# A change to a kernel

A Trainium2 kernel in Tile for eight cores. Each change is traced through the code before it is run; then its result is given, and at the end why.

## The inputs

From the reference program:

~~~python
D_MODEL = 1024
BATCH = 1
SEQ = 256
DEPTH = 1
GRID_W = 64
D_MIX = D_MODEL
D_CONV = D_MIX // 2
D_ATTN = D_MIX - D_CONV
HEAD_DIM = 64
N_HEADS = D_ATTN // HEAD_DIM
CONV_WIDTH = 31
NA_ROWS = 8
NA_COLS = 16
D_FF = -(-8 * D_MODEL // (3 * 256)) * 256
D_IN = 2 * D_CONV + 3 * D_ATTN
EPS = 1e-6
DEPTH_2 = 2
CHUNK = 64
ATTN_WIDTH = D_MODEL // 2
ATTN_HEADS = ATTN_WIDTH // HEAD_DIM
ROPE_DIM = HEAD_DIM // 4
ROPE_THETA = 500000.0
IDX_HEADS = 4
IDX_DIM = 64
IDX_SCALE = (IDX_DIM ** -0.5) * (IDX_HEADS ** -0.5)
TOPK_MAX = 256
QBLOCK = 64
CONV_WIDTH_2 = D_MODEL // 2
CONV_GROUPS = 8
CONV_K = 3
N_BRANCH = 2
MLP_HIDDEN = 4 * D_MODEL
PROJ_SIZES = (ATTN_WIDTH, ATTN_WIDTH, ATTN_WIDTH, IDX_HEADS * IDX_DIM, IDX_DIM, IDX_HEADS,
              CONV_WIDTH_2, CONV_WIDTH_2, CONV_WIDTH_2, N_BRANCH * D_MODEL)
IN_COLS = sum(PROJ_SIZES)
_drawn_inputs = setup_float32
def setup_float32(seed=0):
    out = dict(first_inputs(seed))
    for name, value in second_inputs(seed + 1).items():
        if name != "x":
            out[name + "_2"] = value
    return out
def setup_float32(seed=0):
    import zlib
    import numpy as np
    out = dict(_drawn_inputs(seed))
    spreads = {}
    factors = {'q_norm_g': 5.871,
     'k_norm_g': 7.095,
     'conv_ln_g': 2.86,
     'conv_ln_b': 3.057,
     'norm_final_2': 23.686,
     'rpb': 7.03,
     'norm2_g': 4.217,
     'norm_mix_2': 3.178,
     'norm_mlp_2': 9.408}
    for name, (base, spread) in spreads.items():
        noise = np.random.default_rng([zlib.crc32(name.encode()), seed]).standard_normal(out[name].shape)
        drawn = base * np.exp(spread * noise) if base else spread * noise
        out[name] = __import__('jax').numpy.asarray(drawn.astype(out[name].dtype))
    for name, factor in factors.items():
        out[name] = (out[name] * factor).astype(out[name].dtype)
    return out
def setup_inputs():
    return {k: jnp.asarray(v).astype(jnp.bfloat16) for k, v in setup_float32(0).items()}
~~~

## The kernel

This version passes the check below. Parts that the changes do not touch are left out, as marked.

~~~python
import numpy as np
import ml_dtypes
from concourse import mybir
import concourse.bass as bass
BF = mybir.dt.bfloat16
HF = mybir.dt.float16
F32 = mybir.dt.float32
ACT = mybir.ActivationFunctionType
ALU = mybir.AluOpType
AX = mybir.AxisListType
ENG = mybir.EngineType
G = [list(range(8))]
R8 = ("core_a", "core_b", "hbm")
EPS = 1e-6
NEG = -1e30
DEPTH = 3
def input_shard_spec():
    return {
        "rpb": (None, R8, None, None),
        "dw_kernel": (None, None, R8),
        "dw_bias": (None, R8),
        "conv_w_2": (None, None, R8),
        "w_gate": (None, None, R8),
        "w_up": (None, None, R8),
        "w_down": (None, R8, None),
        "w_mlp_up_2": (None, None, R8),
        "w_mlp_down_2": (None, R8, None),
    }
def _consts():
    bf = ml_dtypes.bfloat16
    ident = np.eye(128, dtype=np.float32)
# ... lines 32 to 38 left out
    rep = np.zeros((128, 128), np.float32)
    for p in range(128):
        rep[p % 32, p] = 1.0
    perm = np.zeros((128, 16), np.float32)
# ... lines 43 to 64 left out
    return c1, c2, cf, adm.astype(bf), ocs
def kernel(tc, ins, outs):
    with tc.manual_schedule(engines={ENG.PE, ENG.Activation, ENG.DVE, ENG.SP}):
        _body(tc, ins, outs)
def _body(tc, ins, outs):
# ... lines 70 to 73 left out
    with tc.sbuf_pool(name="wp", bufs=1) as wp, tc.sbuf_pool(name="ap", bufs=1) as sp, \
            tc.psum_pool(name="ps", bufs=1) as pp:
        def T(name, shape, dt=F32, pool=sp, tag=None, bufs=1):
            return pool.tile(list(shape), dt, name=name, tag=tag or name, bufs=bufs)
        def bank(dt=F32):
            return pp.tile([128, 512 if dt == F32 else 1024], dt, name="bank", tag="bank", bufs=7)
        def xchg(pairs, kind):
            with tc.collective(replica_groups=G, shared_outs=[d for d, _ in pairs], sems=len(pairs)) as cc:
                incs = []
                for s, (dst, src) in zip(cc.sems, pairs):
                    kw = {"repeat": "R p f -> S p R f"} if kind == "ag" else {"rearrange": "R p S f -> S p R f"}
                    if kind == "mix":
                        kw = {"rearrange": "R p S f -> S p R f"} if len(src.shape) == 3 else {"repeat": "R p f -> S p R f"}
                    incs.append(cc.remote_dma_broadcast_einops(dst, src, remote_sem=s, **kw))
                for s, inc, (dst, _) in zip(cc.sems, incs, pairs):
                    cc.wait_inc(s, inc, acquire=[dst])
        mm = nc.tensor.matmul
        V_, A_, P_ = nc.vector, nc.scalar, nc.gpsimd
        wdmas = []
        def wload(out, in_):
            d = nc.sync.dma_start(out=out, in_=in_)
            if len(wdmas) >= DEPTH:
                tc.add_manual_dep(d.ins, wdmas[-DEPTH].ins.name, mybir.DependencyInfo(mybir.DependencyClass.Sync, mybir.DependencyReason.DATA), reason="throttle")
            wdmas.append(d)
# ... lines 98 to 100 left out
        dbank = pp.tile([128, 512], F32, name="dbank", tag="dbank", bufs=1)
        def warm(n):
            for _ in range(n):
                mm(dbank[:], lhsT=dum[:, 0:128], rhs=dum[:], start=True, stop=True)
# ... lines 105 to 108 left out
        A_.dma_start(out=c1[:], in_=nc.inline_tensor(c1_np, name="c1c")[:])
        A_.dma_start(out=vtA[:], in_=ins["norm1_g"][0].rearrange("(k p) -> k p", p=128))
        nc.sync.dma_start(out=xt[:, 1, :], in_=ins["x"][0, 128:256, :])
        ident, rev, ones = c1[:, 0:128], c1[:, 128:256], c1[:, 256:384]
# ... lines 113 to 121 left out
        P_.dma_start(out=vtB[0:31, :], in_=ins["dw_kernel"][0])
        P_.dma_start(out=vtB[31:32, :], in_=ins["dw_bias"][:, :])
        P_.dma_start(out=vtB[32:33, :], in_=ins["q_norm_g"][:, :])
        P_.dma_start(out=vtB[33:34, :], in_=ins["k_norm_g"][:, :])
# ... lines 126 to 142 left out
        mask01, negm, rep, perm = c2[:, 0:256], c2[:, 256:512], c2[0:32, 512:640], c2[0:16, 640:656]
# ... lines 144 to 154 left out
        oC, oS = ocs[:, 0:32], ocs[:, 32:64]
# ... lines 156 to 169 left out
        LD = {}
        def load_in(l):
            wv = ins["w_in_2"][l].rearrange("(k p) c -> p k c", p=128)
            wiq = T(f"wiq{l}", [128, 8, 324], BF, wp)
# ... lines 174 to 182 left out
            LD["in", l] = (wa, wiq, wgt)
        def load_w8(nm, key, l):
            w = T(f"{key}{l}", [128, 4, 1024], BF, wp, "w8", 6)
            v = ins[nm][l].rearrange("(k p) c -> p k c", p=128)
            for j in range(4):
                wload(w[:, j, :], v[:, j, :])
            LD[key, l] = w
        def load_up(l):
            w = T(f"up{l}", [128, 8, 512], BF, wp, "w8", 6)
            v = ins["w_mlp_up_2"][l].rearrange("(k p) c -> p k c", p=128)
            for j in range(4):
                wload(w[:, 2 * j:2 * j + 2, :], v[:, 2 * j:2 * j + 2, :])
            LD["up", l] = w
        def load_m(l):
            w = T(f"wm{l}", [128, 8, 1024], BF, wp, "w16", 2)
            v = ins["w_mix_out_2"][l].rearrange("(k p) c -> p k c", p=128)
            for j in range(8):
                wload(w[:, j, :], v[:, j, :])
            LD["m", l] = w
# ... lines 202 to 209 left out
        mhalf = T("mhalf", [128, 4])
# ... lines 211 to 213 left out
        uus = []
# ... lines 215 to 230 left out
        for t in range(2):
            b0, b1 = bank(BF), bank(BF)
            xb.append((b0, b1))
            for k in range(8):
                nc.tensor.transpose((b0 if k < 4 else b1)[:, 128 * (k % 4):128 * (k % 4) + 128], xt[:, t, 128 * k:128 * k + 128], ident)
        def xev(t, j):
            V_.tensor_tensor(h1[:, 4 * j:4 * j + 4, 128 * t:128 * t + 128], xb[t][j][:, 0:512].rearrange("p (k t) -> p k t", t=128), g1[:, 4 * j:4 * j + 4].unsqueeze(2).to_broadcast([128, 4, 128]), ALU.mult)
        xev(0, 0)
# ... lines 239 to 249 left out
        VB = T("VB", [64, 34])
# ... lines 251 to 265 left out
        for t in range(2):
            A_.activation(th[:, t, :], pz[t][:, 64:128], ACT.Tanh, scale=rx[:, 2 + t:3 + t])
            V_.tensor_scalar(as_[:, t, :], pz[t][:, 0:64], rx[:, t:t + 1], None, ALU.mult)
        for t in range(2):
            V_.scalar_tensor_tensor(u[:, t, :], th[:, t, :], 1.0, as_[:, t, :], ALU.add, ALU.mult)
        for t in range(2):
            for k in range(8):
# ... lines 273 to 288 left out
        V_.reduce_sum(s4[:], sq1[:], axis=AX.X)
        V_.tensor_scalar(s4[:], s4[:], 1.0 / 64, EPS, ALU.mult, ALU.add)
        r4 = T("r4", [128, 4])
        P_.tensor_tensor(r4[:], s4[:], mhalf[:], ALU.pow)
        gqk = T("gqk", [64, 1])
        V_.tensor_scalar(gqk[:], VB[:, 32:33], VB[:, 33:34], 0.125, ALU.mult, ALU.mult)
        for t in range(2):
            V_.tensor_scalar(vb[:, t, :], pzq[t][:, 128:192], rx[:, t:t + 1], None, ALU.mult)
        bias = T("bias", [128, 2, 256], BF)
        V_.tensor_tensor(bias[:], raw[:].rearrange("p t a b -> p t (a b)"), mask01.unsqueeze(1).to_broadcast([128, 2, 256]), ALU.mult)
        qn = T("qn", [128, 4, 64], HF)
        V_.tensor_tensor(qn[:], z4, r4[:].unsqueeze(2).to_broadcast([128, 4, 64]), ALU.mult)
        V_.tensor_tensor(bias[:], bias[:], negm.unsqueeze(1).to_broadcast([128, 2, 256]), ALU.add)
        yc = T("yc", [64, 8, 32], HF)
        A_.activation(yc[:].rearrange("p s t -> p (s t)"), pc[0:64, 0:256], ACT.Identity, bias=dwb, scale=0.5)
        convr = T("convr", [64, 8, 32], HF)
        xchg([(convr[:], yc[:])], "a2a")
        bq = [bank(HF), bank(HF)]
        for t in range(2):
# ... lines 308 to 310 left out
        kT = T("kT", [64, 256], HF)
        V_.tensor_scalar(qT[:], bq[0][0:64, 0:256], gqk[:], None, ALU.mult)
        A_.copy(kT[:], bq[1][0:64, 0:256])
        X = T("X0", [128, 8, 32], F32, sp, "X", 2)
        VC = T("VC", [128, 64])
        VD = T("VD", [128, 64])
        dcw = T("dcw", [128, 6, 64], BF)
        lnv = T("lnv", [64, 16])
        bx = bank(BF)
        for k in range(8):
            nc.tensor.transpose(bx[:, 32 * k:32 * k + 32], xo[:, 128 * k:128 * k + 128], ident[0:32, 0:32])
        nc.tensor.transpose(bx[:, 256:384], vtC[:], ident)
        nc.tensor.transpose(bx[:, 384:512], vtD[:], ident)
        pS = [bank(), bank()]
        for t in range(2):
            mm(pS[t][:, 0:256], lhsT=rev, rhs=bias[:, t, :], start=True, stop=False)
            mm(pS[t][:, 0:256], lhsT=qT[:, 128 * t:128 * t + 128], rhs=kT[:], start=False, stop=True)
        def softmax(pS, n, mid):
            nm = T(f"nm{n}", [128, 2], F32, sp, "nm")
            P = T(f"P{n}", [128, 2, 256], HF, sp, "P")
            sm = T(f"sm{n}", [128, 2], F32, sp, "sm")
            dg = T(f"dg{n}", [128, 2, 128], HF, sp, "dg")
            PT = T(f"PT{n}", [128, 2, 256], HF, sp, "PT")
            for t in range(2):
                V_.tensor_reduce(nm[:, t:t + 1], pS[t][:, 0:256], AX.X, ALU.max, negate=True)
                A_.activation(P[:, t, :], pS[t][:, 0:256], ACT.Exp, bias=nm[:, t:t + 1], accum_out=sm[:, t:t + 1])
            mid()
            for t in range(2):
                V_.reciprocal(sm[:, t:t + 1], sm[:, t:t + 1])
                V_.tensor_scalar(dg[:, t, :], identh, sm[:, t:t + 1], None, ALU.mult)
            b = [bank(), bank()]
            for t in range(2):
                for kt in range(2):
                    mm(b[kt][:, 128 * t:128 * t + 128], lhsT=P[:, t, 128 * kt:128 * kt + 128], rhs=dg[:, t, :], start=True, stop=True)
            V_.tensor_copy(PT[:, 0, :], b[0][:, 0:256])
            A_.copy(PT[:, 1, :], b[1][:, 0:256])
            return PT
        y2 = T("y2", [64, 8, 32], F32, sp, "k0")
        mv = T("mv", [32, 4])
        d2 = T("d2", [32, 2, 32])
        pl = bank()
        def mid1():
            V_.tensor_copy(VC[:, 0:56], bx[:, 256:312])
            V_.tensor_copy(VD[:, 0:56], bx[:, 384:440])
            A_.activation(y2[:], convr[:], ACT.Square)
            for r in range(8):
                mm(pl[0:32, 0:1], lhsT=convr[:, r, :], rhs=ones[0:64, 0:1], start=(r == 0), stop=(r == 7))
            for r in range(8):
                mm(pl[0:32, 1:2], lhsT=y2[:, r, :], rhs=onesf[0:64, 0:1], start=(r == 0), stop=(r == 7))
        PT = softmax(pS, "a", mid1)
        g2 = VC[:, 8:16]
        gmix = [VC[:, 16:24], VC[:, 24:32]]
        gmlp = [VC[:, 32:40], VC[:, 40:48]]
        gfin = VC[:, 48:56]
        V_.tensor_scalar(mv[:, 0:2], pl[0:32, 0:2], 1.0 / 512, None, ALU.mult)
        V_.scalar_tensor_tensor(mv[:, 2:3], mv[:, 0:1], mv[:, 0:1], mv[:, 1:2], ALU.mult, ALU.subtract)
        V_.tensor_scalar(mv[:, 2:3], mv[:, 2:3], -1.0, EPS, ALU.mult, ALU.add)
        P_.tensor_tensor(mv[:, 3:4], mv[:, 2:3], mhalf[0:32, 0:1], ALU.pow)
        po = bank()
        for kt in range(2):
            mm(po[64:128, 0:256], lhsT=vb[:, kt, :], rhs=PT[:, kt, :], start=(kt == 0), stop=(kt == 1))
        oT = T("oT", [128, 8, 32], HF)
        A_.copy(oT[64:128].rearrange("p s t -> p (s t)"), po[64:128, 0:256])
        mixr = T("mixr", [128, 8, 32], HF)
        xchg([(mixr[64:128], oT[64:128])], "a2a")
        V_.tensor_scalar(lnv[:], VD[0:64, 0:16], 0.5, None, ALU.mult)
        V_.tensor_scalar(d2[:, 0, :], id32f, mv[:, 0:1], None, ALU.mult)
        V_.tensor_scalar(d2[:, 1, :], id32f, mv[:, 3:4], None, ALU.mult)
        pb = bank()
        mm(pb[0:64, 0:64], lhsT=onesf[0:32, :], rhs=d2[:], start=True, stop=True)
        yn = T("yn", [64, 8, 32], F32, sp, "k1")
        b832 = lambda a: a.unsqueeze(1).to_broadcast([64, 8, 32])
        v832 = lambda a: a.unsqueeze(2).to_broadcast([64, 8, 32])
        V_.tensor_tensor(yn[:], convr[:], b832(pb[0:64, 0:32]), ALU.subtract)
        V_.tensor_tensor(yn[:], yn[:], b832(pb[0:64, 32:64]), ALU.mult)
        V_.tensor_tensor(yn[:], yn[:], v832(lnv[:, 0:8]), ALU.mult)
        V_.tensor_tensor(yn[:], yn[:], v832(lnv[:, 8:16]), ALU.add)
        th2 = T("th2", [64, 8, 32])
        A_.activation(th2[:], yn[:], ACT.Tanh)
        A_.preload_act_table_set("sqrt_and_others")
        V_.scalar_tensor_tensor(mixr[0:64], th2[:], 1.0, yn[:], ALU.add, ALU.mult)
        V_.tensor_copy(X[:], bx[:, 0:256].rearrange("p (k t) -> p k t", t=32))
        for j in range(6):
            V_.tensor_scalar(dcw[64:128, j, :], ident[64:128, 64:128], VD[64:128, 50 + j:51 + j], None, ALU.mult)
        warm(4)
        H = lambda a: slice(4 * a, 4 * a + 4)
        v3 = lambda b: b[:, 0:128].rearrange("p (m t) -> p m t", t=32)
        class Norm:
            def __init__(self, g, n):
                self.g, self.n = g, n
                self.sq = T(f"sq{n}", [128, 8, 32], BF, sp, "sq")
                self.xg = T(f"xg{n}", [128, 8, 32], F32, sp, "xg")
                self.b = bank()
            def half(self, X, a):
                A_.activation(self.sq[:, H(a), :], X[:, H(a), :], ACT.Square)
                P_.tensor_tensor(self.xg[:, H(a), :], X[:, H(a), :], self.g[:, H(a)].unsqueeze(2).to_broadcast([128, 4, 32]), ALU.mult)
                for k in range(4 * a, 4 * a + 4):
                    mm(self.b[:, 0:32], lhsT=ones, rhs=self.sq[:, k, :], start=(k == 0), stop=(k == 7))
            def finish(self):
                r = T(f"r{self.n}", [128, 32], F32, sp, "r")
                A_.activation(r[:], self.b[:, 0:32], ACT.Sqrt, bias=eps[:], scale=1.0 / 1024)
                V_.reciprocal(r[:], r[:])
                h = T(f"h{self.n}", [128, 8, 32], HF, sp, "h", 2)
                for a in range(2):
                    V_.tensor_tensor(h[:, H(a), :], self.xg[:, H(a), :], r[:].unsqueeze(1).to_broadcast([128, 4, 32]), ALU.mult)
                return h
        def gather(h, n, extra=()):
            hT = T(f"hT{n}", [128, 8, 8, 32], HF, sp, "big4", 5)
            xchg([(hT[:, :, H(a), :].rearrange("p r m t -> p r (m t)"), h[:, H(a), :].rearrange("p m t -> p (m t)")) for a in range(2)] + list(extra), "ag")
            return hT
        def down(X, aT, w, sizes, norm, n):
            pt = T(f"pt{n}", [128, 8, 8, 32], BF, sp, "big4", 5)
            nk = len(sizes)
            for m in range(8):
                b = bank()
                for k in range(nk):
                    mm(b[:, 0:256], lhsT=w[0:sizes[k], k, 128 * m:128 * m + 128], rhs=aT[0:sizes[k], k, :], start=(k == 0), stop=(k == nk - 1))
                dst, src = pt[:, :, m, :], b[:, 0:256].rearrange("p (s t) -> p s t", t=32)
                if m % 2 == 0:
                    V_.tensor_copy(dst, src)
                else:
                    A_.copy(dst, src)
            rv = T(f"rv{n}", [128, 8, 8, 32], BF, sp, "big4", 5)
            xchg([(rv[:, :, H(a), :].rearrange("p r m t -> p r (m t)"), pt[:, :, H(a), :].rearrange("p s m t -> p s (m t)")) for a in range(2)], "a2a")
            Xn = T(f"X{n}", [128, 8, 32], F32, sp, "X", 2)
            for a in range(2):
                warm(2 if a == 0 else 4)
                b = bank()
                for r in range(8):
                    mm(b[:, 0:128], lhsT=ident, rhs=rv[:, r, H(a), :], start=(r == 0), stop=(r == 7))
                V_.tensor_tensor(Xn[:, H(a), :], v3(b), X[:, H(a), :], ALU.add)
                norm.half(Xn, a)
            warm(3)
            return Xn
        X1 = T("X1", [128, 8, 32], F32, sp, "X", 2)
        nrm = Norm(g2, "n2")
        for a in range(2):
            b = bank()
            for m in range(4 * a, 4 * a + 4):
                for k in range(8):
                    mm(b[:, 32 * (m % 4):32 * (m % 4) + 32], lhsT=wo[:, k, 128 * m:128 * m + 128], rhs=mixr[:, k, :], start=(k == 0), stop=(k == 7))
            V_.tensor_tensor(X1[:, H(a), :], v3(b), X[:, H(a), :], ALU.add)
            nrm.half(X1, a)
        X = X1
        load_in(1)
        load_w8("w_conv_out_2", "cv", 1)
        load_w8("w_attn_out_2", "at", 1)
        load_m(1)
        h = nrm.finish()
        A_.preload_act_table_set("exp_and_others")
        hT = gather(h, "g2")
        warm(7)
        aT = T("aT0", [128, 4, 256], BF, sp, "aT")
        SZ = [128, 128, 96]
        pf = [bank() for _ in range(6)]
        for a in range(2):
            for f in range(3):
                n = SZ[f]
                for s, w in enumerate((wg, wu)):
                    for k in range(4 * a, 4 * a + 4):
                        mm(pf[2 * f + s][0:n, 0:256], lhsT=w[:, k, 128 * f:128 * f + n], rhs=hT[:, :, k, :], start=(k == 0), stop=(k == 7))
        for f in range(3):
            n = SZ[f]
            tf = T(f"tf{f}", [128, 256], F32, sp, "tf", 2)
            A_.activation(tf[0:n], pf[2 * f][0:n, 0:256], ACT.Tanh, scale=0.5)
            V_.scalar_tensor_tensor(tf[0:n], tf[0:n], 1.0, pf[2 * f][0:n, 0:256], ALU.add, ALU.mult)
            V_.scalar_tensor_tensor(aT[0:n, f, :], tf[0:n], 0.5, pf[2 * f + 1][0:n, 0:256], ALU.mult, ALU.mult)
        A_.preload_act_table_set("sqrt_and_others")
        nrm = Norm(gmix[0], "m0")
        X = down(X, aT, wd, SZ, nrm, "f")
        for l in range(2):
            wa, wiq, wgt = LD["in", l]
            wcv, wat, wm = LD["cv", l], LD["at", l], LD["m", l]
            h = nrm.finish()
            A_.preload_act_table_set("exp_and_others")
            t1 = T(f"t1{l}", [16, 5, 32], F32, sp, "t1")
            t2 = T(f"t2{l}", [16, 5, 32], F32, sp, "t2")
            iqb = T(f"iqb{l}", [64, 160], HF, sp, "iqb")
            parts = ((128, 1, 256), (0, 4, 0))
            pis = [bank(), bank()]
            for (c0, na, w0), pi in zip(parts, pis):
                for j in range(na):
                    for k in range(8):
                        mm(pi[0:64, 32 * j:32 * j + 32], lhsT=wiq[:, k, w0 + 64 * j:w0 + 64 * j + 64], rhs=h[:, k, :], start=(k == 0), stop=(k == 7))
                A_.copy(iqb[:, c0:c0 + 32 * na], pi[0:64, 0:32 * na])
            for c0, na, w0 in parts:
                pp_ = bank()
                mm(pp_[0:16, 0:32 * na], lhsT=perm, rhs=iqb[0:16, c0:c0 + 32 * na], start=True, stop=True)
                cN = lambda a: a.unsqueeze(1).to_broadcast([16, na, 32])
                iv = iqb[0:16, c0:c0 + 32 * na].rearrange("p (a t) -> p a t", t=32)
                V_.tensor_tensor(t1[:, 0:na], iv, cN(oC), ALU.mult)
                V_.tensor_tensor(t2[:, 0:na], pp_[0:16, 0:32 * na].rearrange("p (a t) -> p a t", t=32), cN(oS), ALU.mult)
                V_.tensor_tensor(iv, t1[:, 0:na], t2[:, 0:na], ALU.add)
            ikT = T(f"ikT{l}", [64, 8, 32], HF, sp, "ikT")
            hT = gather(h, f"gm{l}", [(ikT[:], iqb[:, 128:160])])
            pw = bank()
            for hd in range(4):
                for k in range(8):
                    mm(pw[32 * hd:32 * hd + 32, 0:4], lhsT=h[:, k, :], rhs=wiq[:, k, 320:324], start=(k == 0), stop=(k == 7))
            iw = T(f"iw{l}", [128, 1], F32, sp, "iw")
            iwj = T(f"iwj{l}", [128, 4], F32, sp, "iwj")
            V_.scalar_tensor_tensor(iwj[:], pw[:, 0:4], 1.0, dia, ALU.mult, ALU.mult, accum_out=iw[:])
            warm(2)
            pA = [bank(), bank()]
            for a in range(2):
                for i, s in enumerate((2, 0)):
                    for k in range(4 * a, 4 * a + 4):
                        mm(pA[i][:, 0:256], lhsT=wa[:, k, s:s + 2, :], rhs=hT[:, :, k, :], start=(k == 0), stop=(k == 7))
            qk = T(f"qk{l}", [64, 2, 256], HF, sp, "qk")
            cBC = T(f"cBC{l}", [128, 2, 256], F32, sp, "cBC")
            A_.copy(qk[:, 1, :], pA[0][0:64, 0:256])
            A_.copy(cBC[64:128, 1, :], pA[0][64:128, 0:256])
            A_.activation(qk[:, 0, :], pA[1][0:64, 0:256], ACT.Copy, scale=0.125)
            pL = bank()
            for hd in range(4):
                mm(pL[32 * hd:32 * hd + 32, 0:256], lhsT=iqb[:, 32 * hd:32 * hd + 32], rhs=ikT[:], start=True, stop=True)
            rl = T(f"rl{l}", [128, 256], F32, sp, "rl")
            V_.tensor_scalar(rl[:], pL[:, 0:256], 0.0, iw[:], ALU.max, ALU.mult)
            pD = bank()
            for k in range(8):
                mm(pD[64:128, 0:256], lhsT=wa[:, k, 4, :], rhs=hT[:, :, k, :], start=(k == 0), stop=(k == 7))
            pX = bank()
            mm(pX[0:32, 0:256], lhsT=ident[0:32, 0:32], rhs=adm[:], start=True, stop=False)
            mm(pX[0:32, 0:256], lhsT=sel, rhs=rl[:], start=False, stop=True)
            uu = uus[l]
            V_.tensor_tensor(uu[64:128, 2:258], cBC[64:128, 1, :], pD[64:128, 0:256], ALU.mult)
            pP = bank()
            for i in (1, 0):
                mm(pP[0:16, 256 * i:256 * i + 256], lhsT=perm, rhs=qk[0:16, i, :], start=True, stop=True)
            zp = T(f"zp{l}", [16, 2, 256], F32, sp, "zp")
            A_.copy(zp[:].rearrange("p a t -> p (a t)"), pP[0:16, :])
            A_.copy(cBC[64:128, 0, :], pA[1][64:128, 0:256])
            u1 = T(f"u1{l}", [16, 2, 256], F32, sp, "u1")
            for i in (1, 0):
                P_.tensor_tensor(u1[:, i, :], qk[0:16, i, :], rC, ALU.mult)
                P_.tensor_tensor(zp[:, i, :], zp[:, i, :], rS, ALU.mult)
                P_.tensor_tensor(qk[0:16, i, :], u1[:, i, :], zp[:, i, :], ALU.add)
            pcv = bank()
            for j in range(3):
                mm(pcv[64:128, 0:256], lhsT=dcw[64:128, 3 * l + j, :], rhs=uu[64:128, j:j + 256], start=(j == 0), stop=(j == 2))
            pv = bank()
            for r in range(8):
                o = pv[32 * (r % 4):32 * (r % 4) + 32, 64 * (r // 4):64 * (r // 4) + 64]
                for k in range(8):
                    mm(o, lhsT=hT[:, r, k, :], rhs=wa[:, k, 5, :], start=(k == 0), stop=(k == 7))
            v2 = T(f"v{l}", [128, 2, 64], HF, sp, "v")
            A_.copy(v2[:].rearrange("p a d -> p (a d)"), pv[:, 0:128])
            sd = T(f"sd{l}", [128, 8, 2, 32], HF, sp, "sd")
            for s in range(2):
                pg = bank()
                for k in range(8):
                    mm(pg[:, 0:256], lhsT=wgt[:, k, s, :], rhs=hT[:, :, k, :], start=(k == 0), stop=(k == 7))
                A_.activation(sd[:, :, s, :], pg[:, 0:256].rearrange("p (s t) -> p s t", t=32), ACT.Tanh, scale=0.5)
            sc = T(f"sc{l}", [32, 256], F32, sp, "sc")
            m8 = T(f"m8{l}", [32, 8], F32, sp, "m8", 2)
            cv = T(f"cv{l}", [128, 8, 32], HF, sp, "cv")
            src = pX[0:32, 0:256]
            for it in range(8):
                V_.max(m8[:], src)
                V_.match_replace(sc[:], m8[:], src, -3e38)
                src = sc[:]
                if it == 2:
                    V_.tensor_tensor(cv[64:128].rearrange("p s t -> p (s t)"), cBC[64:128, 0, :], pcv[64:128, 0:256], ALU.mult)
            mb = T(f"mb{l}", [32, 256], BF, sp, "mb")
            V_.tensor_scalar(mb[:], sc[:], -2e38, NEG, ALU.is_gt, ALU.mult)
            cr = T(f"cr{l}", [128, 8, 32], HF, sp, "cr")
            gr = T(f"gr{l}", [128, 8, 64], HF, sp, "gr")
            kr = T(f"kr{l}", [64, 8, 256], HF, sp, "big4", 5)
            vr = T(f"vr{l}", [128, 8, 128], HF, sp, "vr")
            qr = T(f"qr{l}", [64, 8, 32], HF, sp, "qr")
            xchg([(vr[:], v2[:].rearrange("p a d -> p (a d)")),
                  (kr[:], qk[:, 1, :]),
                  (qr[:], qk[:, 0, :].rearrange("p (s t) -> p s t", t=32)),
                  (cr[64:128], cv[64:128]), (gr[:], sd[:].rearrange("p s a t -> p s (a t)"))], "mix")
            crn = T(f"crn{l}", [128, 4, 32], HF, sp, "crn")
            crv = cr[64:128].rearrange("p (k two) t -> p two k t", two=2)
            A_.copy(crn[0:64], crv[:, 0])
            A_.copy(crn[64:128], crv[:, 1])
            pS = [bank(), bank()]
            for gq in range(2):
                for q4 in range(4):
                    mm(pS[gq][32 * q4:32 * q4 + 32, 0:256], lhsT=qr[:, 4 * gq + q4, :], rhs=kr[:, 4 * gq + q4, :], start=True, stop=False, skip_group_check=True)
            pyc = bank()
            for m in range(8):
                for k in range(4):
                    mm(pyc[:, 32 * m:32 * m + 32], lhsT=wcv[:, k, 128 * m:128 * m + 128], rhs=crn[:, k, :], start=(k == 0), stop=(k == 3))
            mc = T(f"mc{l}", [128, 8, 32], HF, sp, "mc")
            V_.scalar_tensor_tensor(mc[:], gr[:, :, 32:64], 1.0, pyc[:, 0:256].rearrange("p (m t) -> p m t", t=32), ALU.add, ALU.mult)
            bm = [bank(), bank()]
            def mixmm(rhs, ks, first, last):
                for m in range(8):
                    for k in ks:
                        mm(bm[m // 4][:, 32 * (m % 4):32 * (m % 4) + 32], lhsT=wm[:, k, 128 * m:128 * m + 128], rhs=rhs[:, k, :],
                           start=(first and m % 4 == 0 and k == ks[0]), stop=(last and k == ks[-1]), skip_group_check=True)
            mixmm(mc, range(8), True, False)
            for gq in range(2):
                mm(pS[gq][:, 0:256], lhsT=rep, rhs=mb[:], start=False, stop=True, skip_group_check=True)
            PT = softmax(pS, f"b{l}", lambda: warm(3))
            A_.preload_act_table_set("sqrt_and_others")
            po = bank()
            for hd in range(8):
                for kt in range(2):
                    mm(po[64 * (hd % 2):64 * (hd % 2) + 64, 32 * (hd // 2):32 * (hd // 2) + 32], lhsT=vr[:, hd, 64 * kt:64 * kt + 64], rhs=PT[:, kt, 32 * hd:32 * hd + 32], start=(kt == 0), stop=(kt == 1))
            ao = T(f"ao{l}", [128, 4, 32], HF, sp, "ao")
            V_.tensor_copy(ao[:].rearrange("p s t -> p (s t)"), po[:, 0:128])
            ma = T(f"ma{l}", [128, 8, 32], HF, sp, "ma")
            for a in range(2):
                b = bank()
                for m in range(4 * a, 4 * a + 4):
                    for k in range(4):
                        mm(b[:, 32 * (m % 4):32 * (m % 4) + 32], lhsT=wat[:, k, 128 * m:128 * m + 128], rhs=ao[:, k, :], start=(k == 0), stop=(k == 3))
                V_.scalar_tensor_tensor(ma[:, H(a), :], gr[:, H(a), 0:32], 1.0, v3(b), ALU.add, ALU.mult)
            mixmm(ma, range(0, 4), False, False)
            mixmm(ma, range(4, 8), False, True)
            Xm = T(f"Xm{l}", [128, 8, 32], F32, sp, "X", 2)
            nrm = Norm(gmlp[l], f"p{l}")
            for a in range(2):
                V_.scalar_tensor_tensor(Xm[:, H(a), :], v3(bm[a]), 0.5, X[:, H(a), :], ALU.mult, ALU.add)
                nrm.half(Xm, a)
            warm(3)
            X = Xm
            if l == 0:
# ... lines 633 to 635 left out
            h = nrm.finish()
            hT = gather(h, f"gp{l}")
            warm(7)
            aT = T(f"aT{l + 1}", [128, 4, 256], BF, sp, "aT")
            pu = [bank() for _ in range(4)]
            for a in range(2):
                for f in range(4):
                    for k in range(4 * a, 4 * a + 4):
                        mm(pu[f][:, 0:256], lhsT=wup[:, k, 128 * f:128 * f + 128], rhs=hT[:, :, k, :], start=(k == 0), stop=(k == 7))
            for f in range(4):
                rl2 = T(f"rl2{l}{f}", [128, 256], F32, sp, "rl2", 2)
                A_.activation(rl2[:], pu[f][:, 0:256], ACT.Relu)
                V_.tensor_tensor(aT[:, f, :], rl2[:], pu[f][:, 0:256], ALU.mult)
            nrm = Norm(gmix[1] if l == 0 else gfin, f"e{l}")
            X = down(X, aT, wdn, [128] * 4, nrm, f"d{l}")
        h = nrm.finish()
        fo = T("fo", [32, 1024], BF, sp, "vr", 1)
        for a in range(2):
            b = bank(HF)
            for k in range(4):
                nc.tensor.transpose(b[0:32, 128 * k:128 * k + 128], h[:, 4 * a + k, :], identh)
            if a == 0:
                V_.tensor_copy(fo[:, 0:512], b[0:32, 0:512])
            else:
                A_.copy(fo[:, 512:1024], b[0:32, 0:512])
        fr = T("fr", [32, 8, 1024], BF, wp, "w16", 2)
        xchg([(fr[:, :, 512 * a:512 * a + 512], fo[:, 512 * a:512 * a + 512]) for a in range(2)], "ag")
        ov = out[0].rearrange("(r t) d -> t r d", t=32)
        for a in range(2):
            nc.sync.dma_start(out=ov[:, :, 512 * a:512 * a + 512], in_=fr[:, :, 512 * a:512 * a + 512])
~~~

## The check

Each version is built for the chip and then run in the instruction-level simulator with its race detector on. The run must end, and the outputs must be finite and agree with the reference within bounds. A version can fail by a data race, a semaphore race, a deadlock, NaN or inf, wrong values, a read of memory that it has not written, or a refusal by the build. The simulator fills memory that was never written with NaN and refuses most reads of bytes that still belong to an earlier tile. Tile gives a tile its slot at its first write; tiles of one tag take their slots in the order in which the code first writes them, while other ready work may be reordered; a deadlock over slots is found when the kernel is built. The race detector takes semaphore waits and drains, with what follows from them, as order. Queue order serves between TensorE's matmuls and transposes, except in the row-tile case below; on another engine it does not order a compute instruction's write after an earlier compute instruction's read, whatever the distance. It also counts as data races, when nothing orders them, two engines on one PSUM bank and 32-partition quadrant, reads included; two matmuls from different row tiles of one tiling mode into one bank and quadrant; and two Pool instructions in which different Q7 cores both read or both write the same 16 partitions, the cores being counted from each operand's start partition. A wait on an engine's compute instruction covers its earlier compute instructions. Most reads of SBUF or PSUM bytes last written under another tensor's name are refused, padding included.

## Change 1, to the kernel above

~~~diff
--- before.py
+++ after.py
@@ -325,7 +325,7 @@
         for t in range(2):
             mm(pS[t][:, 0:256], lhsT=rev, rhs=bias[:, t, :], start=True, stop=False)
             mm(pS[t][:, 0:256], lhsT=qT[:, 128 * t:128 * t + 128], rhs=kT[:], start=False, stop=True)
-        def softmax(pS, n, mid):
+        def softmax(pS, n, mid, mid2):
             nm = T(f"nm{n}", [128, 2], F32, sp, "nm")
             P = T(f"P{n}", [128, 2, 256], HF, sp, "P")
             sm = T(f"sm{n}", [128, 2], F32, sp, "sm")
@@ -342,6 +342,7 @@
             for t in range(2):
                 for kt in range(2):
                     mm(b[kt][:, 128 * t:128 * t + 128], lhsT=P[:, t, 128 * kt:128 * kt + 128], rhs=dg[:, t, :], start=True, stop=True)
+            mid2()
             V_.tensor_copy(PT[:, 0, :], b[0][:, 0:256])
             A_.copy(PT[:, 1, :], b[1][:, 0:256])
             return PT
@@ -357,15 +358,16 @@
                 mm(pl[0:32, 0:1], lhsT=convr[:, r, :], rhs=ones[0:64, 0:1], start=(r == 0), stop=(r == 7))
             for r in range(8):
                 mm(pl[0:32, 1:2], lhsT=y2[:, r, :], rhs=onesf[0:64, 0:1], start=(r == 0), stop=(r == 7))
-        PT = softmax(pS, "a", mid1)
+        def mid2():
+            V_.tensor_scalar(mv[:, 0:2], pl[0:32, 0:2], 1.0 / 512, None, ALU.mult)
+            V_.scalar_tensor_tensor(mv[:, 2:3], mv[:, 0:1], mv[:, 0:1], mv[:, 1:2], ALU.mult, ALU.subtract)
+            V_.tensor_scalar(mv[:, 2:3], mv[:, 2:3], -1.0, EPS, ALU.mult, ALU.add)
+            P_.tensor_tensor(mv[:, 3:4], mv[:, 2:3], mhalf[0:32, 0:1], ALU.pow)
+        PT = softmax(pS, "a", mid1, mid2)
         g2 = VC[:, 8:16]
         gmix = [VC[:, 16:24], VC[:, 24:32]]
         gmlp = [VC[:, 32:40], VC[:, 40:48]]
         gfin = VC[:, 48:56]
-        V_.tensor_scalar(mv[:, 0:2], pl[0:32, 0:2], 1.0 / 512, None, ALU.mult)
-        V_.scalar_tensor_tensor(mv[:, 2:3], mv[:, 0:1], mv[:, 0:1], mv[:, 1:2], ALU.mult, ALU.subtract)
-        V_.tensor_scalar(mv[:, 2:3], mv[:, 2:3], -1.0, EPS, ALU.mult, ALU.add)
-        P_.tensor_tensor(mv[:, 3:4], mv[:, 2:3], mhalf[0:32, 0:1], ALU.pow)
         po = bank()
         for kt in range(2):
             mm(po[64:128, 0:256], lhsT=vb[:, kt, :], rhs=PT[:, kt, :], start=(kt == 0), stop=(kt == 1))
@@ -374,6 +376,7 @@
         mixr = T("mixr", [128, 8, 32], HF)
         xchg([(mixr[64:128], oT[64:128])], "a2a")
         V_.tensor_scalar(lnv[:], VD[0:64, 0:16], 0.5, None, ALU.mult)
+        V_.tensor_copy(X[:], bx[:, 0:256].rearrange("p (k t) -> p k t", t=32))
         V_.tensor_scalar(d2[:, 0, :], id32f, mv[:, 0:1], None, ALU.mult)
         V_.tensor_scalar(d2[:, 1, :], id32f, mv[:, 3:4], None, ALU.mult)
         pb = bank()
@@ -389,10 +392,7 @@
         A_.activation(th2[:], yn[:], ACT.Tanh)
         A_.preload_act_table_set("sqrt_and_others")
         V_.scalar_tensor_tensor(mixr[0:64], th2[:], 1.0, yn[:], ALU.add, ALU.mult)
-        V_.tensor_copy(X[:], bx[:, 0:256].rearrange("p (k t) -> p k t", t=32))
-        for j in range(6):
-            V_.tensor_scalar(dcw[64:128, j, :], ident[64:128, 64:128], VD[64:128, 50 + j:51 + j], None, ALU.mult)
-        warm(4)
+        warm(5)
         H = lambda a: slice(4 * a, 4 * a + 4)
         v3 = lambda b: b[:, 0:128].rearrange("p (m t) -> p m t", t=32)
         class Norm:
@@ -421,9 +421,13 @@
         def down(X, aT, w, sizes, norm, n):
             pt = T(f"pt{n}", [128, 8, 8, 32], BF, sp, "big4", 5)
             nk = len(sizes)
+            first = [bank() for _ in range(4)]
+            for k in range(nk):
+                for m in range(4):
+                    mm(first[m][:, 0:256], lhsT=w[0:sizes[k], k, 128 * m:128 * m + 128], rhs=aT[0:sizes[k], k, :], start=(k == 0), stop=(k == nk - 1))
             for m in range(8):
-                b = bank()
-                for k in range(nk):
+                b = first[m] if m < 4 else bank()
+                for k in range(nk if m >= 4 else 0):
                     mm(b[:, 0:256], lhsT=w[0:sizes[k], k, 128 * m:128 * m + 128], rhs=aT[0:sizes[k], k, :], start=(k == 0), stop=(k == nk - 1))
                 dst, src = pt[:, :, m, :], b[:, 0:256].rearrange("p (s t) -> p s t", t=32)
                 if m % 2 == 0:
@@ -434,7 +438,7 @@
             xchg([(rv[:, :, H(a), :].rearrange("p r m t -> p r (m t)"), pt[:, :, H(a), :].rearrange("p s m t -> p s (m t)")) for a in range(2)], "a2a")
             Xn = T(f"X{n}", [128, 8, 32], F32, sp, "X", 2)
             for a in range(2):
-                warm(2 if a == 0 else 4)
+                warm(2 if a == 0 else 1)
                 b = bank()
                 for r in range(8):
                     mm(b[:, 0:128], lhsT=ident, rhs=rv[:, r, H(a), :], start=(r == 0), stop=(r == 7))
@@ -476,6 +480,8 @@
             V_.scalar_tensor_tensor(tf[0:n], tf[0:n], 1.0, pf[2 * f][0:n, 0:256], ALU.add, ALU.mult)
             V_.scalar_tensor_tensor(aT[0:n, f, :], tf[0:n], 0.5, pf[2 * f + 1][0:n, 0:256], ALU.mult, ALU.mult)
         A_.preload_act_table_set("sqrt_and_others")
+        for j in range(6):
+            V_.tensor_scalar(dcw[64:128, j, :], ident[64:128, 64:128], VD[64:128, 50 + j:51 + j], None, ALU.mult)
         nrm = Norm(gmix[0], "m0")
         X = down(X, aT, wd, SZ, nrm, "f")
         for l in range(2):
@@ -486,21 +492,28 @@
             t1 = T(f"t1{l}", [16, 5, 32], F32, sp, "t1")
             t2 = T(f"t2{l}", [16, 5, 32], F32, sp, "t2")
             iqb = T(f"iqb{l}", [64, 160], HF, sp, "iqb")
-            parts = ((128, 1, 256), (0, 4, 0))
-            pis = [bank(), bank()]
-            for (c0, na, w0), pi in zip(parts, pis):
-                for j in range(na):
-                    for k in range(8):
-                        mm(pi[0:64, 32 * j:32 * j + 32], lhsT=wiq[:, k, w0 + 64 * j:w0 + 64 * j + 64], rhs=h[:, k, :], start=(k == 0), stop=(k == 7))
-                A_.copy(iqb[:, c0:c0 + 32 * na], pi[0:64, 0:32 * na])
-            for c0, na, w0 in parts:
-                pp_ = bank()
-                mm(pp_[0:16, 0:32 * na], lhsT=perm, rhs=iqb[0:16, c0:c0 + 32 * na], start=True, stop=True)
+            pk, pi = bank(), bank()
+            for j in (4, 0, 1, 2, 3):
+                for k in range(8):
+                    o = pk[0:64, 0:32] if j == 4 else pi[0:64, 32 * j:32 * j + 32]
+                    mm(o, lhsT=wiq[:, k, 64 * j:64 * j + 64], rhs=h[:, k, :], start=(k == 0), stop=(k == 7))
+                if j == 1:
+                    pr0 = bank()
+                    mm(pr0[0:16, 0:32], lhsT=perm, rhs=iqb[0:16, 128:160], start=True, stop=True)
+                if j == 4:
+                    A_.copy(iqb[:, 128:160], pk[0:64, 0:32])
+            A_.copy(iqb[:, 0:128], pi[0:64, 0:128])
+            def rope_own(pr, c0, na):
                 cN = lambda a: a.unsqueeze(1).to_broadcast([16, na, 32])
                 iv = iqb[0:16, c0:c0 + 32 * na].rearrange("p (a t) -> p a t", t=32)
                 V_.tensor_tensor(t1[:, 0:na], iv, cN(oC), ALU.mult)
-                V_.tensor_tensor(t2[:, 0:na], pp_[0:16, 0:32 * na].rearrange("p (a t) -> p a t", t=32), cN(oS), ALU.mult)
+                V_.tensor_tensor(t2[:, 0:na], pr[0:16, 0:32 * na].rearrange("p (a t) -> p a t", t=32), cN(oS), ALU.mult)
                 V_.tensor_tensor(iv, t1[:, 0:na], t2[:, 0:na], ALU.add)
+            rope_own(pr0, 128, 1)
+            warm(1)
+            pr1 = bank()
+            mm(pr1[0:16, 0:128], lhsT=perm, rhs=iqb[0:16, 0:128], start=True, stop=True)
+            rope_own(pr1, 0, 4)
             ikT = T(f"ikT{l}", [64, 8, 32], HF, sp, "ikT")
             hT = gather(h, f"gm{l}", [(ikT[:], iqb[:, 128:160])])
             pw = bank()
@@ -510,44 +523,45 @@
             iw = T(f"iw{l}", [128, 1], F32, sp, "iw")
             iwj = T(f"iwj{l}", [128, 4], F32, sp, "iwj")
             V_.scalar_tensor_tensor(iwj[:], pw[:, 0:4], 1.0, dia, ALU.mult, ALU.mult, accum_out=iw[:])
-            warm(2)
+            warm(4)
             pA = [bank(), bank()]
-            for a in range(2):
-                for i, s in enumerate((2, 0)):
-                    for k in range(4 * a, 4 * a + 4):
-                        mm(pA[i][:, 0:256], lhsT=wa[:, k, s:s + 2, :], rhs=hT[:, :, k, :], start=(k == 0), stop=(k == 7))
             qk = T(f"qk{l}", [64, 2, 256], HF, sp, "qk")
             cBC = T(f"cBC{l}", [128, 2, 256], F32, sp, "cBC")
+            pL, pX, pD = bank(), bank(), bank()
+            for i, s, a in ((0, 2, 0), (1, 0, 0), (0, 2, 1)):
+                for k in range(4 * a, 4 * a + 4):
+                    mm(pA[i][:, 0:256], lhsT=wa[:, k, s:s + 2, :], rhs=hT[:, :, k, :], start=(k == 0), stop=(k == 7))
             A_.copy(qk[:, 1, :], pA[0][0:64, 0:256])
             A_.copy(cBC[64:128, 1, :], pA[0][64:128, 0:256])
-            A_.activation(qk[:, 0, :], pA[1][0:64, 0:256], ACT.Copy, scale=0.125)
-            pL = bank()
             for hd in range(4):
                 mm(pL[32 * hd:32 * hd + 32, 0:256], lhsT=iqb[:, 32 * hd:32 * hd + 32], rhs=ikT[:], start=True, stop=True)
             rl = T(f"rl{l}", [128, 256], F32, sp, "rl")
             V_.tensor_scalar(rl[:], pL[:, 0:256], 0.0, iw[:], ALU.max, ALU.mult)
-            pD = bank()
-            for k in range(8):
-                mm(pD[64:128, 0:256], lhsT=wa[:, k, 4, :], rhs=hT[:, :, k, :], start=(k == 0), stop=(k == 7))
-            pX = bank()
+            for k in range(4, 8):
+                mm(pA[1][:, 0:256], lhsT=wa[:, k, 0:2, :], rhs=hT[:, :, k, :], start=False, stop=(k == 7))
+            A_.activation(qk[:, 0, :], pA[1][0:64, 0:256], ACT.Copy, scale=0.125)
             mm(pX[0:32, 0:256], lhsT=ident[0:32, 0:32], rhs=adm[:], start=True, stop=False)
+            pP = [bank(), bank()]
+            mm(pP[1][0:16, 0:256], lhsT=perm, rhs=qk[0:16, 1, :], start=True, stop=True)
             mm(pX[0:32, 0:256], lhsT=sel, rhs=rl[:], start=False, stop=True)
-            uu = uus[l]
-            V_.tensor_tensor(uu[64:128, 2:258], cBC[64:128, 1, :], pD[64:128, 0:256], ALU.mult)
-            pP = bank()
-            for i in (1, 0):
-                mm(pP[0:16, 256 * i:256 * i + 256], lhsT=perm, rhs=qk[0:16, i, :], start=True, stop=True)
+            mm(pP[0][0:16, 0:256], lhsT=perm, rhs=qk[0:16, 0, :], start=True, stop=True)
             zp = T(f"zp{l}", [16, 2, 256], F32, sp, "zp")
-            A_.copy(zp[:].rearrange("p a t -> p (a t)"), pP[0:16, :])
-            A_.copy(cBC[64:128, 0, :], pA[1][64:128, 0:256])
             u1 = T(f"u1{l}", [16, 2, 256], F32, sp, "u1")
             for i in (1, 0):
+                A_.copy(zp[:, i, :], pP[i][0:16, 0:256])
                 P_.tensor_tensor(u1[:, i, :], qk[0:16, i, :], rC, ALU.mult)
                 P_.tensor_tensor(zp[:, i, :], zp[:, i, :], rS, ALU.mult)
                 P_.tensor_tensor(qk[0:16, i, :], u1[:, i, :], zp[:, i, :], ALU.add)
-            pcv = bank()
-            for j in range(3):
-                mm(pcv[64:128, 0:256], lhsT=dcw[64:128, 3 * l + j, :], rhs=uu[64:128, j:j + 256], start=(j == 0), stop=(j == 2))
+            for k in range(8):
+                mm(pD[64:128, 0:256], lhsT=wa[:, k, 4, :], rhs=hT[:, :, k, :], start=(k == 0), stop=(k == 7))
+            uu = uus[l]
+            A_.copy(cBC[64:128, 0, :], pA[1][64:128, 0:256])
+            sd = T(f"sd{l}", [128, 8, 2, 32], HF, sp, "sd")
+            for s in range(2):
+                pg = bank()
+                for k in range(8):
+                    mm(pg[:, 0:256], lhsT=wgt[:, k, s, :], rhs=hT[:, :, k, :], start=(k == 0), stop=(k == 7))
+                A_.activation(sd[:, :, s, :], pg[:, 0:256].rearrange("p (s t) -> p s t", t=32), ACT.Tanh, scale=0.5)
             pv = bank()
             for r in range(8):
                 o = pv[32 * (r % 4):32 * (r % 4) + 32, 64 * (r // 4):64 * (r // 4) + 64]
@@ -555,12 +569,7 @@
                     mm(o, lhsT=hT[:, r, k, :], rhs=wa[:, k, 5, :], start=(k == 0), stop=(k == 7))
             v2 = T(f"v{l}", [128, 2, 64], HF, sp, "v")
             A_.copy(v2[:].rearrange("p a d -> p (a d)"), pv[:, 0:128])
-            sd = T(f"sd{l}", [128, 8, 2, 32], HF, sp, "sd")
-            for s in range(2):
-                pg = bank()
-                for k in range(8):
-                    mm(pg[:, 0:256], lhsT=wgt[:, k, s, :], rhs=hT[:, :, k, :], start=(k == 0), stop=(k == 7))
-                A_.activation(sd[:, :, s, :], pg[:, 0:256].rearrange("p (s t) -> p s t", t=32), ACT.Tanh, scale=0.5)
+            pcv = bank()
             sc = T(f"sc{l}", [32, 256], F32, sp, "sc")
             m8 = T(f"m8{l}", [32, 8], F32, sp, "m8", 2)
             cv = T(f"cv{l}", [128, 8, 32], HF, sp, "cv")
@@ -569,7 +578,11 @@
                 V_.max(m8[:], src)
                 V_.match_replace(sc[:], m8[:], src, -3e38)
                 src = sc[:]
-                if it == 2:
+                if it == 0:
+                    V_.tensor_tensor(uu[64:128, 2:258], cBC[64:128, 1, :], pD[64:128, 0:256], ALU.mult)
+                    for j in range(3):
+                        mm(pcv[64:128, 0:256], lhsT=dcw[64:128, 3 * l + j, :], rhs=uu[64:128, j:j + 256], start=(j == 0), stop=(j == 2))
+                if it == 3:
                     V_.tensor_tensor(cv[64:128].rearrange("p s t -> p (s t)"), cBC[64:128, 0, :], pcv[64:128, 0:256], ALU.mult)
             mb = T(f"mb{l}", [32, 256], BF, sp, "mb")
             V_.tensor_scalar(mb[:], sc[:], -2e38, NEG, ALU.is_gt, ALU.mult)
@@ -578,34 +591,36 @@
             kr = T(f"kr{l}", [64, 8, 256], HF, sp, "big4", 5)
             vr = T(f"vr{l}", [128, 8, 128], HF, sp, "vr")
             qr = T(f"qr{l}", [64, 8, 32], HF, sp, "qr")
-            xchg([(vr[:], v2[:].rearrange("p a d -> p (a d)")),
+            xchg([(cr[64:128], cv[64:128]), (gr[:], sd[:].rearrange("p s a t -> p s (a t)")),
+                  (vr[:], v2[:].rearrange("p a d -> p (a d)")),
                   (kr[:], qk[:, 1, :]),
-                  (qr[:], qk[:, 0, :].rearrange("p (s t) -> p s t", t=32)),
-                  (cr[64:128], cv[64:128]), (gr[:], sd[:].rearrange("p s a t -> p s (a t)"))], "mix")
+                  (qr[:], qk[:, 0, :].rearrange("p (s t) -> p s t", t=32))], "mix")
             crn = T(f"crn{l}", [128, 4, 32], HF, sp, "crn")
             crv = cr[64:128].rearrange("p (k two) t -> p two k t", two=2)
             A_.copy(crn[0:64], crv[:, 0])
             A_.copy(crn[64:128], crv[:, 1])
+            pyc = bank()
+            for m in range(8):
+                for k in range(4):
+                    mm(pyc[:, 32 * m:32 * m + 32], lhsT=wcv[:, k, 128 * m:128 * m + 128], rhs=crn[:, k, :], start=(k == 0), stop=(k == 3))
             pS = [bank(), bank()]
             for gq in range(2):
                 for q4 in range(4):
                     mm(pS[gq][32 * q4:32 * q4 + 32, 0:256], lhsT=qr[:, 4 * gq + q4, :], rhs=kr[:, 4 * gq + q4, :], start=True, stop=False, skip_group_check=True)
-            pyc = bank()
-            for m in range(8):
-                for k in range(4):
-                    mm(pyc[:, 32 * m:32 * m + 32], lhsT=wcv[:, k, 128 * m:128 * m + 128], rhs=crn[:, k, :], start=(k == 0), stop=(k == 3))
+            for gq in range(2):
+                mm(pS[gq][:, 0:256], lhsT=rep, rhs=mb[:], start=False, stop=True, skip_group_check=True)
             mc = T(f"mc{l}", [128, 8, 32], HF, sp, "mc")
-            V_.scalar_tensor_tensor(mc[:], gr[:, :, 32:64], 1.0, pyc[:, 0:256].rearrange("p (m t) -> p m t", t=32), ALU.add, ALU.mult)
             bm = [bank(), bank()]
             def mixmm(rhs, ks, first, last):
                 for m in range(8):
                     for k in ks:
                         mm(bm[m // 4][:, 32 * (m % 4):32 * (m % 4) + 32], lhsT=wm[:, k, 128 * m:128 * m + 128], rhs=rhs[:, k, :],
                            start=(first and m % 4 == 0 and k == ks[0]), stop=(last and k == ks[-1]), skip_group_check=True)
-            mixmm(mc, range(8), True, False)
-            for gq in range(2):
-                mm(pS[gq][:, 0:256], lhsT=rep, rhs=mb[:], start=False, stop=True, skip_group_check=True)
-            PT = softmax(pS, f"b{l}", lambda: warm(3))
+            def midl():
+                V_.scalar_tensor_tensor(mc[:], gr[:, :, 32:64], 1.0, pyc[:, 0:256].rearrange("p (m t) -> p m t", t=32), ALU.add, ALU.mult)
+                warm(1)
+                mixmm(mc, range(8), True, False)
+            PT = softmax(pS, f"b{l}", midl, lambda: warm(1))
             A_.preload_act_table_set("sqrt_and_others")
             po = bank()
             for hd in range(8):
~~~

### Trace

1. The diff in order.
 - softmax gains `mid2`, called after the `b` matmuls.
 - The `mv` statistics move into `mid2` (bank `pl`, DVE and Pool).
 - The `X` copy from `bx` moves before `d2`. The `dcw` writes move into the first MLP, ahead of its `down`. Warm counts change (bank `dbank`).
 - `down`: four banks `first`, with k as the outer loop.
 - Index projection: `parts` becomes `pk`, `pi`, `pr0`, `pr1` (`iqb`, `t1`, `t2`).
 - Branch projections: `pA`, `pL`, `pX`, `pD`, and `pP` split into two banks; `zp` is filled per half.
 - `sd` moves before `pv`; the `uu` product and the `pcv` matmuls move into the top-k loop.
 - The "mix" pairs are reordered; `pyc` precedes `pS`; the mask matmuls move up; `mc` and the first `mixmm` enter softmax as `midl`.

2. `mid2`, first softmax. DVE order is now max, max, the `VC` and `VD` copies, two reciprocals with the `dg` writes, `mv`, then PT. Does anything on PE need PT before `pl` is filled? The `pl` matmuls are in `mid1`, before the `b` matmuls on PE, and need only `convr` and `y2`. `pl` is therefore complete without PT. Pool writes `mv[:, 3:4]`, which `d2` reads later; both are accesses to one tile, so the dependence is tracked. Every operand of that Pool op starts at partition 0. Banks live at the `b` writes: `bx`, `pl`, `b` twice, which is four. The statement order keeps it within seven.

3. `X` and `dcw`. `X` is copied from `bx[:, 0:256]`, written by transposes long before, so `bx` is released earlier than it was. Its first reader is the `X1` addition. `dcw` reads `VD[64:128, 50 + j:51 + j]`. The columns up to 56 come from `VD[:, 0:56]` in `mid1`, and `VD` has its own tag, so nothing replaces it in between. The first reader of `dcw` is `pcv` at l = 0, after `down`. Closed by tracked edges, on DVE and to PE.

4. `down`. Can four open banks exceed the pool? At the first call `pf` holds up to six of seven. `first[0]` takes the seventh; `first[1]` and `first[2]` take `pf[0]` and `pf[1]` after f = 0; `first[3]` takes a bank of f = 1. Those releases need ACT tanh and DVE products only; the f loop has no PE input left pending, and `tf` has two buffers. No cycle arises. `Norm` calls `bank()` earlier, but its first write is in `half`.
 Values: k = 0 runs m = 0..3 with start; k = 1 accumulates; k = 2, with 96 rows, stops. One group is open per bank, so no start flag clears another's bits, as the Trainium skill states for the bank and quadrant zero region. For m = 4..7 the old loop runs, and `range(0)` skips m < 4. The bank for m = 4 needs one of three others, freed by DVE or ACT. In the layer calls `pu` holds four, which is easier. `pt` and `rv` keep their order in "big4".

5. Index projection. Old `w0` = 256 for the key equals 64·4, and the queries use 64·0 to 64·3, so the columns agree. PE runs j = 4 into `pk`, j = 0 and 1 into `pi`, then `pr0`, then j = 2 and 3. Does `pr0` read `iqb[:,128:160]` before it is written? The ACT copy is emitted at j = 4, before the matmul at j = 1, and gives a tracked RAW edge. `pr0` falls between completed column groups of `pi` and uses another bank.
 `rope_own(pr0, 128, 1)` writes `iqb[0:16,128:160]` after `pr0` read it. The second call covers columns 0..127 after the ACT copy and `pr1`. `t1` and `t2` are reused by DVE; Tile tracks the WAR between the two calls. The key send and `pL` come after both. Operands start at partition 0, so the DVE two-input quadrant condition is not raised.

6. Branch projections. The list `(0,2,0),(1,0,0),(0,2,1)` gives `pA[0]` k 0..3 with start at 0, `pA[1]` k 0..3 with start at 0, then `pA[0]` k 4..7. Later `pA[1]` gets k 4..7 with `wa[:, k, 0:2, :]`, start False and stop at 7. Does anything clear its bits in between? Only `pL` matmuls intervene, in another tile and so another bank. ACT reads of `pA[0]` follow its k = 7, and reads of `pA[1]` follow its own.
 Slots by first write: `pk`, `pi`, `pr0`, `pr1`, `pw`, `pA[0]`, `pA[1]`, `pL`, `pX`, `pP[1]`, `pP[0]`, `pD`, `pg`, `pg`, `pv`, `pcv`. At `pD` the tiles with later uses in code are `pA[1]` and `pX`; the rest were given their reads earlier. At `pv` they are `pX` and `pD`. Seven suffice, and the needed ACT and DVE reads do not wait on later PE work.

7. Rotary halves. `pP[1]` reads `qk[0:16,1,:]` before Pool rewrites it, and `pP[0]` likewise for half 0. ACT fills `zp[:, i, :]` from 16 partitions and 256 columns; Pool multiplies it in SBUF, so no Pool operand is in PSUM. ACT's copy of half 0 is disjoint from Pool's half 1. All Pool operands start at partition 0, so Q7 cores match. `pX` opens with `adm`, closes with `sel`; `pP[1]` between them is another bank.

8. Top-k loop. At it = 0 DVE reads `pX` twice, then forms `uu` from `cBC[64:128,1]` and `pD`, and PE then writes `pcv`. `pD` is complete on PE well before. PE queue: `pD`, `pg` twice, `pv`, `pcv`; none waits on top-k beyond it = 0. At it = 3 DVE reads `pcv` and `cBC[64:128,0]`, copied by ACT earlier. Columns 0 and 1 of `uu` are filled in lines left out, as before; this change does not touch them. `sc` is used from it = 1 onward, unaffected by the moved product.

9. The exchange. Each source keeps its rank: `cv`, `sd` and the query are three-dimensional and take the rearrange form; `v2` and `qk[:, 1, :]` are two-dimensional and take the repeat form. `zip(cc.sems, pairs)` pairs each send with its own semaphore and wait in either order. No pair needs another's arrival to be ready, so the order creates no cycle.

10. Attention. `pyc` needs `crn`, from `cr`. `pS` quadrants start with K = 64 at row 0; the mask matmul with `rep` has K = 32, also at row 0, and adds on set bits. Could adjacent matmuls now collide across row tiles? Both begin at row 0, so they are not different row tiles; TensorE queue order serves. Closed.
 In `midl`, `mc` waits for `pyc` and `gr`, and PE then runs `mixmm`, then `b`. Live at the `b` writes: `bm` twice, `b` twice and at most `pS[1]`, so five at most. `pyc` and `pS` have all their readers by then, so `po` gets a slot. The `bm` flags are unchanged: start only at the first matmul of each bank, so later columns overwrite on clear bits. `ma` follows with two more banks beside `bm`, `po`, and then the norm bank: six at most.

11. Names: `parts` and `pp_` have no later use in the printed lines; rebinding `a` and `s` does not affect `H`, which takes its own argument. New operands are existing shapes, and SBUF grows by nothing. `_consts` and `load_in` are partly left out; column offsets rest on the old code's indices.

12. Weighing: no fault was found. The riskiest new access is the split accumulation of `pA[1]` across `pL`, closed by separate banks and `start=False` for k 4..7; next is the bank pressure in `down` and `midl`, closed by readers that need no later PE work. The forecast is a pass, with residual doubt over slot timing in the builder.

Verdict before the run: it passes the check (chance of passing: 82 in 100).

### Result

The version passed the check.

## Why change 1 passed

A near version read memory that it had not written, or went out of bounds:

~~~text
concourse.bass_interp.WorkerFailure: Worker process crashed during simulation: 1 (exit code 1), 2 (exit code 1), 3 (exit code 1), 4 (exit code 1), 5 (exit code 1), 6 (exit code 1), 7 (exit code 1), 8 (exit code 1)
Worker 1 raised RuntimeError: Attempt to read data for sbuf tensor uu0_228 (id: 35) accessed memory that's partially uninitialized
(The other workers' errors are in this exception's `raised`, and on stderr.)
~~~

From that version to this one:

~~~diff
--- before.py
+++ after.py
@@ -571,6 +571,4 @@
             A_.copy(v2[:].rearrange("p a d -> p (a d)"), pv[:, 0:128])
             pcv = bank()
-            for j in range(3):
-                mm(pcv[64:128, 0:256], lhsT=dcw[64:128, 3 * l + j, :], rhs=uu[64:128, j:j + 256], start=(j == 0), stop=(j == 2))
             sc = T(f"sc{l}", [32, 256], F32, sp, "sc")
             m8 = T(f"m8{l}", [32, 8], F32, sp, "m8", 2)
@@ -583,4 +581,6 @@
                 if it == 0:
                     V_.tensor_tensor(uu[64:128, 2:258], cBC[64:128, 1, :], pD[64:128, 0:256], ALU.mult)
+                    for j in range(3):
+                        mm(pcv[64:128, 0:256], lhsT=dcw[64:128, 3 * l + j, :], rhs=uu[64:128, j:j + 256], start=(j == 0), stop=(j == 2))
                 if it == 3:
                     V_.tensor_tensor(cv[64:128].rearrange("p s t -> p (s t)"), cBC[64:128, 0, :], pcv[64:128, 0:256], ALU.mult)
~~~

The place where it could most easily have broken is the convolution input `uu`. Its product moved into the top-k loop, and `pcv` must read it afterwards. In the passing version both stand under `if it == 0:`: first `V_.tensor_tensor(uu[64:128, 2:258], cBC[64:128, 1, :], pD[64:128, 0:256], ALU.mult)`, then the three matmuls with `rhs=uu[64:128, j:j + 256]`. The rule comes from the code and Tile's dependence tracking: a read waits only for writes traced before it, so emission order decides what it depends on.

The near version emitted the same matmuls right after `pcv = bank()`, ahead of the loop. At l = 0 nothing printed had yet filled columns 2 to 257, and no wait tied the matmuls to the later product. Its message names `uu0_228` as "partially uninitialized". The message names no instruction, but these three matmuls are the only printed reads of `uu`, and the two versions differ only in where they stand. The passing kernel before the change also wrote `uu` first. The `cv` product at `it == 3` still follows `pcv`. What a chip would do with the near version is not run.

The trace in hindsight. The forecast was right. Step 8 decided it: DVE "then forms `uu`", "and PE then writes `pcv`", which is the order the near version lacked. Step 6 is false in "Only `pL` matmuls intervene": the four `pA[0]` matmuls for k 4..7 also stand between `pA[1]` k 3 and k 4; they use another bank, so its conclusion holds. Step 8 is false in "`sc` is used from it = 1 onward": `match_replace(sc[:], ...)` writes it at it = 0; the reads start at 1. Its claim on `uu` columns 0 and 1 rests on left-out lines, as do step 11's offsets from `load_in`. The pass settles the doubts on slot timing in the builder and those columns for the simulator.

To carry over. When a producer is moved into a later loop, check that every reader is emitted after it, because Tile orders a read only behind writes already traced.
